# A change to a kernel

A Trainium2 kernel in raw Bass. Each change is traced through the code before it is run; then its result is given, and at the end why.

## The inputs

From the reference program:

~~~python
D_MODEL = 1024
BATCH = 1
SEQ = 256
DEPTH = 2
DEC_BATCH = 8
DEC_SEQ = 8
PAST_LEN = 1024
PAGE_SIZE = 128
H_A = 6
H_B = 6
H_C = 4
N_HEADS_TOT = H_A + H_B + H_C
D_HEAD = D_MODEL // N_HEADS_TOT
D_MIX = N_HEADS_TOT * D_HEAD
D_C = D_HEAD // 2
H_IDX = 8
D_IDX = D_HEAD
TOPK_MAX = 256
DIL_CFG = ((128, 1), (512, 4), (2048, 16))
A_WIN = 2048
N_BUCKETS = 32
MAX_DIST = 128
D_FF = 4 * D_MODEL
Q_BLOCK = 128
DN_ALPHA = (2 * DEPTH) ** 0.25
DN_BETA = (8 * DEPTH) ** -0.25
LN_EPS = 1e-5
PROJ_SIZES = (H_A * D_HEAD, H_A * D_HEAD, H_A * D_HEAD,
              H_B * D_HEAD, H_B * D_HEAD, H_B * D_HEAD,
              H_IDX * D_IDX, D_IDX, H_IDX,
              H_C * 2 * D_C, H_C * 2 * D_C, H_C * 2 * D_C)
N_IN = sum(PROJ_SIZES)
kernel_name = 'hybrid_dilated_dsa_diff_decoder'
~~~

The reference program's inputs, by name, type and shape:

~~~text
x_prompt: float32 [1, 256, 1024]
x_sample: float32 [8, 8, 1024]
cache_a_k: float32 [2, 8, 1024, 6, 64]
cache_a_v: float32 [2, 8, 1024, 6, 64]
cache_b_k: float32 [2, 80, 128, 6, 64]
cache_b_v: float32 [2, 80, 128, 6, 64]
cache_b_ik: float32 [2, 80, 128, 64]
cache_c_k: float32 [2, 80, 128, 4, 2, 32]
cache_c_v: float32 [2, 80, 128, 4, 64]
page_table: int32 [8, 8]
c_prompt: float32 [1, 1024]
c_sample: float32 [8, 1024]
rel_bias: float32 [32, 16]
w_ada_mix: float32 [2, 1024, 3072]
b_ada_mix: float32 [2, 3072]
w_in: float32 [2, 1024, 3656]
lam: float32 [2, 4, 32]
subln_g: float32 [2, 64]
w_o: float32 [2, 1024, 1024]
ln1_g: float32 [2, 1024]
ln1_b: float32 [2, 1024]
w_ada_mlp: float32 [2, 1024, 3072]
b_ada_mlp: float32 [2, 3072]
w_up: float32 [2, 1024, 4096]
w_down: float32 [2, 4096, 1024]
ln2_g: float32 [2, 1024]
ln2_b: float32 [2, 1024]
~~~

## The kernel

This version passes the check below. Parts that the changes do not touch are left out, as marked.

~~~python
import math
from contextlib import ExitStack
import numpy as np
import concourse.bass as bass
from concourse import mybir
F32 = mybir.dt.float32
BF16 = mybir.dt.bfloat16
I32 = mybir.dt.int32
ALU = mybir.AluOpType
ACT = mybir.ActivationFunctionType
AX_X = mybir.AxisListType.X
ds = bass.ds
P = 128
# ... lines 14 to 16 left out
TP = 256
NB = 8
NT = 8
TS = NB * NT
T = TP + TS
PAST = 1024
L = PAST + NT
# ... lines 24 to 26 left out
HA = HB = 6
HC = 4
HI = 8
H = HA + HB + HC
# ... lines 31 to 34 left out
TOPK_P = min(256, TP // 4)
TOPK_S = min(256, L // 4)
# ... lines 37 to 46 left out
RING = 4
# ... lines 48 to 55 left out
def some(kind, l, first, last):
    return [(kind, l, i) for i in range(first, last)]
def weave(dense, ada):
    out, taken = [], 0
    for n, d in enumerate(dense):
# ... lines 61 to 68 left out
MADE_AT = {m: n for n, m in enumerate(MADE)}
BESIDE = [(some("mix", 0, 16, ADA_T) if l == 0 else []) + some("mlp", l, 0, 16) for l in range(DEPTH)]
GAP = [some("mlp", l, 16, 20) for l in range(DEPTH)]
GAP2 = [some("mix", l + 1, 20, ADA_T) if l + 1 < DEPTH else [] for l in range(DEPTH)]
def mlp_tiles(l):
    dense = some("up", l, 0, UP_T) + some("down", l, 0, DOWN_T)
    mix = some("mix", l + 1, 0, 20) if l + 1 < DEPTH else []
    return dense[:4] + weave(dense[4:8], some("mlp", l, 20, ADA_T)) + weave(dense[8:60], mix) + dense[60:]
def proj_tiles(l):
    dense = [("feat", l, m) for m in FEATS] + some("v", l, 0, V_T)
    return dense[:1] + weave(dense[1:13], BESIDE[l]) + dense[13:]
START = [2, 1]
DOTS = [{6: 2, 7: 2, 8: 3, 9: 3, 10: 3, 11: 3}, {5: 2, 6: 2, 7: 2, 8: 2, 9: 2, 10: 3, 11: 3}]
def dots_behind(l, n):
    upto = [sum(c for m, c in DOTS[l].items() if m < x) for x in (n, n + 1)]
    return range(*upto)
FIRST = [t for q in (0, 2, 1, 3) for t in some("mix", 0, 4 * q, 4 * q + 4)]
INDEX = [[("feat", l, m) for m in INDEXED] for l in range(DEPTH)]
PROJ = [proj_tiles(l) for l in range(DEPTH)]
MID = [[("feat", l, m) for m in LATE] for l in range(DEPTH)]
MIXOUT = [some("wo", l, 0, WO_T) for l in range(DEPTH)]
MLP = [mlp_tiles(l) for l in range(DEPTH)]
STREAM = FIRST + [t for l in range(DEPTH) for t in (*(INDEX[l] if l == 0 else []), *PROJ[l], *MID[l], *MIXOUT[l], *GAP[l],
                                                    *MLP[l][4:], *GAP2[l])]
PLACE = {t: n for n, t in enumerate(STREAM)}
# ... lines 94 to 99 stand in the diff
ROW = 1024
K_AT, CK_AT, CV_AT, V_AT_ = 0, NPG * 384, NPG * 512, NPG * 640
SLOT = NPG * ROW
CHECKED = "every page number was checked where the indexer's keys of the first layer were loaded"
UNITS = 2 * NB
ITEMS = 16
PAGES = NPG * 16
PAIRS = NB // 2
P_ADA, P_LN, P_SUB, P_NLAM, P_COEF = 0, 48, 80, 81, 82
NPAR = 83
AT_O = [0, 1, 2, 4, 5, 6, 3, 7]
class Signal:
    def __init__(self, sem, per, depth=0, each=1):
        self.sem, self.per, self.each, self.spare = sem, per, each, depth * each
    def done(self, l, n):
        return (l * self.per + n + 1) * self.each + self.spare
    def free(self, l, n):
        return (l * self.per + n + 1) * self.each
class Unit:
    def __init__(self, n):
        self.n, self.b, self.s, self.second = n, n % NB, n % 2, n >= NB
        self.q, self.k, self.qc, self.kc = (QB, KB, QC + 1, KC + 1) if self.second else (QA, KA, QC, KC)
        self.v, self.vc = (VB, VC + P) if self.second else (VA, VC)
        self.o = 4 if self.second else 0
SLOTS = [*([n] for n in range(13)), [13, 14], [15], [ITEMS]]
def item(n):
    qt, g = n % 2, (6, 0, 1, 2, 7, 3, 4, 5)[n // 2]
    return qt, g, (P if qt == 0 else TP), (2 if g < 6 else 4)
def repeat(ap, n):
    return bass.AP(ap.tensor, ap.offset, [*[list(x) for x in ap.ap], [0, n]])
def program(nc, a, out):
    ctx = ExitStack()
    with ctx:
        def sb(name, shape, dt=F32):
            return ctx.enter_context(nc.sbuf_tensor(name, shape, dt))
        def sem(name):
            return ctx.enter_context(nc.semaphore(name))
        xT = sb("xT", [P, KD, T])
        hT = sb("hT", [P, KD, T])
        oT = sb("oT", [P, KD, T])
        zT = sb("zT", [P, NZ, T])
        vp = sb("vp", [P, 2, D])
        vs = sb("vs", [P, D])
        pbias = sb("pbias", [P, H, TP])
        sbias = [sb(f"sbias{e}", [P, L]) for e in range(2)]
        ring = sb("ring", [P, RING, KD, P])
        wkibuf = sb("wki", [P, KD * (P + HI)])
        wki = wkibuf[:, :].rearrange("p (k m) -> p k m", k=KD)
        acc = wkibuf[:, 0:2 * T].rearrange("p (e t) -> p e t", e=2)
        big = sb("big", [P, 2 * SLOT])
        kv = big[:, :].rearrange("p (s w) -> p s w", s=2)
        k_in, v_in = ([kv[:, s, at:at + A_W].rearrange("p (j w) -> p j w", j=NPG) for s in range(2)] for at in (K_AT, V_AT_))
        ck_in, cv_in = ([kv[:, s, at:at + NPG * P].rearrange("p (j w) -> p j w", j=NPG) for s in range(2)]
                        for at in (CK_AT, CV_AT))
        uT = big[:, 0:FF // P * T].rearrange("p (m t) -> p m t", t=T)
# ... lines 155 to 161 stand in the diff
        rnew = sb("rnew", [P, PAIRS * NT])
        S = sb("S", [P, 2, L])
        znew = sb("znew", [P, 2 * (TS - NT) + NT])
        ptbuf = sb("ptbuf", [P, 9 * P])
        PT = ptbuf[:, :].rearrange("p (j r) -> p j r", j=9)
        osb = sb("osb", [P, P])
        workbuf = sb("workbuf", [P, L])
        work = workbuf[0:TS, :]
        ahead = [x.rearrange("p (k m) -> p k m", k=KD)
                 for m in range(6) for x in (big[:, KD * P * (4 + m):KD * P * (5 + m)],
                                             zT[:, :, :].rearrange("p z t -> p (z t)")[:, KD * P * m:KD * P * (m + 1)])]
        spare = [big[:, FF // P * T + KD * P * m:FF // P * T + KD * P * (m + 1)].rearrange("p (k m) -> p k m", k=KD)
                 for m in range(4)]
        index = [x.rearrange("p (k m) -> p k m", k=KD)
                 for whole in (oT[:, :, :].rearrange("p k t -> p (k t)"), vp[:, :, :].rearrange("p e d -> p (e d)"))
                 for x in (whole[:, 0:KD * P], whole[:, KD * P:2 * KD * P])]
        ik = [x[:, 0:PAST].rearrange("p (j w) -> p j w", j=NPG)
              for x in (*(big[:, FF // P * T + PAST * s:FF // P * T + PAST * s + PAST] for s in range(6)),
                        workbuf, ptbuf)]
        sel = sb("sel", [P, L], BF16)
        psc = sb("psc", [P, 384])
        psel = sb("psel", [P, 384], BF16)
        adaT = sb("adaT", [P, 2 * DEPTH, 24, NCOND])
        par_all = sb("par_all", [P, DEPTH, NPAR])
        gain = sb("gain", [P, KD, NCOND])
        shift = sb("shift", [P, KD, NCOND])
        sq = sb("sq", [P, 2, T])
        rstd = sb("rstd", [P, T])
        tmp = sq[:, 0, :]
        ident = sb("ident", [P, P])
        ident16 = sb("ident16", [P, P], BF16)
        onesd = sb("onesd", [P, P])
        oneshd = sb("oneshd", [P, P])
        zscale = sb("zscale", [P, NZ])
        cT = sb("cT", [P, KD, NCOND])
        sgm = sb("sgm", [P, KD, NCOND])
        cz = sb("cz", [P, KD, G])
        relb = sb("relb", [34, H])
        rep = sb("rep", [HI, 2 * HI * NT])
        tmask = sb("tmask", [2 * HI * NT, TS])
        selB = sb("selB", [P, NB, G], BF16)
        turnO = sb("turnO", [P, 4 * 2 * NT])
        ismap1 = sb("ismap1", [P, 2])
        epsc = sb("epsc", [P, 1])
        smask = sb("smask", [TS, NT])
        lamb = S[:, 0, 0:DEPTH * 4 * DC].rearrange("p (l a d) -> p l a d", l=DEPTH, a=4)
        lp = S[:, 1, 0:DEPTH * 2 * DC].rearrange("p (e d) -> p e d", d=DC)
        ls = sb("ls", [P, DEPTH * 2])
        cmask = sb("cmask", [P, TP])
        ptab = sb("ptab", [1, NB * NPG], I32)
        wiq = sb("wiq", [P, 2, HI])
        m8 = sb("m8", [P, 2, 8])
        mx = sb("mx", [P, 2, 4])
        nmx = sb("nmx", [P, 2, 4])
        sm = sb("sm", [P, 2, 4])
# ... lines 217 to 223 stand in the diff
        ld_cond = sem("ld_cond")
        ld_begin = sem("ld_begin")
        ld_first = sem("ld_first")
        ld_x = sem("ld_x")
        ld_const = sem("ld_const")
        ld_w = [sem(f"ld_w{s}") for s in range(RING)]
        ld_ahead = [sem(f"ld_ahead{m}") for m in range(6)]
        ld_up = [sem(f"ld_up{m}") for m in range(4)]
        ld_index = [sem(f"ld_index{m}") for m in range(4)]
        ld_wki = sem("ld_wki")
        ld_ik = [sem(f"ld_ik{b}") for b in range(NB)]
        ld_k = [sem(f"ld_k{s}") for s in range(2)]
        ld_v = [sem(f"ld_v{s}") for s in range(2)]
        ld_ck = [sem(f"ld_ck{s}") for s in range(2)]
        ld_cv = [sem(f"ld_cv{s}") for s in range(2)]
        ld_dist = sem("ld_dist")
        st_dist = sem("st_dist")
        st_a = sem("st_a")
        st_state = sem("st_state")
        st_y = sem("st_y")
        zeroed = sem("zeroed")
        dist_ps = sem("dist_ps")
        dist_sb = sem("dist_sb")
        sig_exp = sem("sig_exp")
        silu_done = sem("silu_done")
        lam_sum = sem("lam_sum")
        lam_exp = sem("lam_exp")
        tile_used = sem("tile_used")
        ada_row = sem("ada_row")
        ada_tp = sem("ada_tp")
        ada_set = sem("ada_set")
        h_prompt = Signal(sem("h_prompt"), 2 * KD)
        h_sample = Signal(sem("h_sample"), 2 * KD)
        v_set = Signal(sem("v_set"), 8)
        z_ps = Signal(sem("z_ps"), 1)
        z_set = Signal(sem("z_set"), NZ, 2)
        wi_ps = Signal(sem("wi_ps"), 1)
        wi_set = Signal(sem("wi_set"), 1)
        pd_ps = Signal(sem("pd_ps"), 2 * HI)
        pd_relu = Signal(sem("pd_relu"), 2 * HI, 2)
        pd_acc = Signal(sem("pd_acc"), 2 * HI, 4)
        psel_set = Signal(sem("psel_set"), 1)
        qi_set = Signal(sem("qi_set"), 1)
        sn_ps = Signal(sem("sn_ps"), 1)
        sn_relu = Signal(sem("sn_relu"), 1)
        sd_ps = Signal(sem("sd_ps"), PAIRS)
        sd_relu = Signal(sem("sd_relu"), PAIRS, 1)
        sc_ps = Signal(sem("sc_ps"), PAIRS, 2)
        sc_sum = Signal(sem("sc_sum"), 1)
# ... lines 273 to 302 left out
        ln_msq = Signal(sem("ln_msq"), 2)
        ln_var = Signal(sem("ln_var"), 2)
        ln_std = Signal(sem("ln_std"), 2)
        ln_n = Signal(sem("ln_n"), 2 * KD)
        ln_x = Signal(sem("ln_x"), 2 * KD, 1)
        index_ps = sem("index_ps")
        ln_mean = sem("ln_mean")
        ln_less = sem("ln_less")
        ln_y = sem("ln_y")
        up_ps = Signal(sem("up_ps"), 4)
        up_relu = Signal(sem("up_relu"), FF // P, 2)
        up_set = Signal(sem("up_set"), FF // P, 2)
        block = ctx.enter_context(nc.Block())
        begin = [(ident[:], a["ident"]), (par_all[:, :, 0:P_NLAM], a["params"])]
        first = [(relb[0:32, :], a["rel_bias"]), (relb[32:34, :], a["relrows"]), (onehot, a["onehot"]),
                 (ptab[:], a["page_table"]), (S[:, 0, 0:DEPTH * 4 * DC], a["lam"].to_broadcast([P, DEPTH * 4 * DC])),
                 (ismap1[:], a["ismap1"]), (zscale[:], a["zscale"])]
        consts = [(ident16[:], a["ident16"]), (onesd[:], a["onesd"]), (oneshd[:], a["oneshd"]),
                  (rep[:], a["rep"]), (tmask[:], a["tmask"]), (selB[0:TS], a["selB"]),
                  (turnO[3 * G:, 6 * NT:], a["sumC"][0:G, 0:2 * NT]), (cmask[:], a["cmask"]), (smask[:], a["smask"])]
        N_BEGIN = 16 * len(begin)
        N_FIRST = 16 * len(first)
        N_CONST = 16 * len(consts)
        N_DIST = 16 * (HA + HB + 2 * HC + P // REP)
        UNIT = [Unit(n) for n in range(UNITS)]
        def used(t):
# ... lines 329 to 336 stand in the diff
            return bank[1 - n % 2]
        def late_bank(i):
            return bank[5 if i else 3]
        def gn_bank(c):
            return bank[(4, 2)[c]]
        def v_bank(g, tt):
            return (0, 1, 5, 6)[2 * g + tt]
        def up_bank(m):
            return bank[(5, 6, 0, 1)[m] if m < 4 else 6 + m % 2]
        def wo_bank(m):
            return bank[(5, 6, 0, 1)[m % 4]]
        def less_bank(k):
            return bank[k]
        def mean_bank(j):
            return bank[(2, 0)[j]]
        def square_bank(j):
            return bank[(7, 1)[j]]
        def ada_group(t):
            kind, l, i = t
            q = i // 4
            if kind == "mix" and l == 0 and q in (1, 2):
                q = 3 - q
            return 12 * l + (6 if kind == "mlp" else 0) + q
        def ring_at(t):
            n = PLACE[t]
# ... lines 362 to 366 left out
        def _(sp):
            def load(t):
                kind, l, i = t
                n, r = PLACE[t], ring_at(t)
                if RING <= r < 2 * RING:
                    sp.wait_ge(tile_used, r - RING + 1)
                elif r >= RING:
                    sp.wait_ge(tile_used, n - RING + 1)
                sp.dma_start(ring[:, r % RING].rearrange("p k m -> p (k m)"),
                             a["tiles"][l * TILES + AT[kind] + i]).then_inc(ld_w[r % RING], 16)
            def load_ahead(m):
                kind, l, i = FIRST[RING + m]
                sp.dma_start(ahead[m].rearrange("p k m -> p (k m)"), a["tiles"][l * TILES + AT[kind] + i]
                             ).then_inc(ld_ahead[m // 2], 16)
            def copy_cache(l, n):
                b, p0 = n // 4, 32 * (n % 4)
                sp.dma_start(out["cache_a"][l * NB + b, p0:p0 + 32, :],
                             a["cache_a"][l * NB + b, p0:p0 + 32, :]).then_inc(st_a, 16)
            def pages(b, why=None):
                sp.sem_inc(passed, 1)
                _, at = nc.values_load_multi_w_load_instructions(ptab[0:1, ds(b * NPG, NPG)], [mybir.EngineType.SP],
                                                                 min_val=0, max_val=N_PHYS - 1,
                                                                 skip_runtime_bounds_check_because=why)
                return at
            def load_pages(l, at, pool, w0, dst, signal, which=range(NPG)):
                for j in which:
                    sp.dma_start(dst[:, j, :], pool[ds(at[j] + l * N_PHYS, 1), :, w0:w0 + dst.shape[2]]
                                 .rearrange("o p w -> (o p) w")).then_inc(signal, 16)
            def load_ik(l, b):
                load_pages(l, pages(b, CHECKED if l else None), a["pool_ik"], 0, ik[b], ld_ik[b])
            def load_a(l, u, half, *fours):
                for e in fours:
                    n, at = A_W // 2, (K_AT, V_AT_)[half]
                    sp.dma_start(kv[:, u.s, at + n * e:at + n * e + n],
                                 a["cache_a"][l * NB + u.b, :, half * A_W + n * e:half * A_W + n * e + n]
                                 ).then_inc((ld_k, ld_v)[half][u.s], 16)
            def load_b(l, u, at, half):
                load_pages(l, at, a["pool_bv" if half else "pool_bk"], 0, (k_in, v_in)[half][u.s], (ld_k, ld_v)[half][u.s])
# ... lines 405 to 411 stand in the diff
                    at = G * (h // 2) + NT * (h % 2)
                    sp.dma_start(sbias[e][at:at + NT, :],
                                 bass.AP(dist_s.tensor, n * row + NT - 1, [[NDIST - 1, NT], [1, L]])).then_inc(ld_dist, 16)
                elif n < HA + HB + 2 * HC:
                    r = n - HA - HB
                    at = 3 * G + r % HC * NT
                    sp.dma_start(sbias[r // HC][at:at + NT, :],
                                 bass.AP(dist_s.tensor, (HA + HB + r // 2) * row + NT - 1, [[NDIST - 1, NT], [1, L]])
                                 ).then_inc(ld_dist, 16)
# ... lines 421 to 427 stand in the diff
                load(t)
            for m in range(4):
                load_ahead(m)
            sp.dma_start(xT[:], a["x"]).then_inc(ld_x, 16)
            for t in INDEX[0]:
                load(t)
            for m in range(4, 12):
                load_ahead(m)
            for l in range(DEPTH):
                if l:
                    sp.wait_ge(ln_n.sem, ln_n.done(l - 1, 2 * KD - 1))
                sp.dma_start(wkibuf[:], a["wki"][l].rearrange("p k m -> p (k m)")).then_inc(ld_wki, 16)
                if l == 0:
                    sp.wait_ge(ld_first, N_FIRST)
                    for b in range(2):
                        load_ik(l, b)
                at, d = None, 0
                for n, t in enumerate(PROJ[l]):
                    load(t)
# ... lines 447 to 453 stand in the diff
                        continue
                    if d in (2, 3):
                        load_a(l, UNIT[0], 0, d - 2)
                    if d in (4, 5):
                        load_a(l, UNIT[0], 1, d - 4)
                    if d in (6, 7):
                        at = pages(0, CHECKED) if d == 6 else at
                        load_c(l, UNIT[0], at, d - 6)
                    if d in (9, 10):
                        if d == 9:
                            sp.wait_ge(sd_ps.sem, sd_ps.done(l, PAIRS - 1))
                        load_a(l, UNIT[1], 0, d - 9)
                    if d in (11, 12):
                        load_a(l, UNIT[1], 1, d - 11)
                    if d in (13, 14):
                        at = pages(1, CHECKED) if d == 13 else at
                        load_c(l, UNIT[1], at, d - 13)
                    d += 1
                for t in MID[l][:RING - 1]:
                    load(t)
                def load_keys(u, at):
                    if u.second:
                        load_b(l, u, at, 0)
                    else:
                        load_a(l, u, 0, 0, 1)
                        load_c(l, u, at, 0)
                at = pages(2, CHECKED)
                sp.wait_ge(u_s.sem, u_s.done(l, 0))
                load_keys(UNIT[2], at)
                for u in UNIT[:-2]:
                    then, after = UNIT[u.n + 2], UNIT[u.n + 3] if u.n + 3 < UNITS else None
                    at, was = pages(after.b, CHECKED) if after else None, at
                    if after:
                        sp.wait_ge(u_s.sem, u_s.done(l, u.n + 1))
# ... lines 488 to 490 left out
                    sp.wait_ge(u_o.sem, u_o.done(l, u.n))
# ... lines 492 to 498 left out
                sp.wait_ge(u_o.sem, u_o.done(l, UNITS - 1))
                for m in range(4):
                    sp.dma_start(spare[m].rearrange("p k m -> p (k m)"), a["tiles"][l * TILES + UP_AT + m]
# ... lines 502 to 505 left out
                for t in MLP[l][4:]:
                    load(t)
                    if t[0] == "up" or t[0] == "down":
                        if d == 8:
                            sp.wait_ge(up_ps.sem, up_ps.done(l, 3))
# ... lines 511 to 514 left out
                        if d == 28:
                            sp.wait_ge(v_set.sem, v_set.done(l, 7))
                            sp.dma_start(out["vs"][l], vs[0:TS, :]).then_inc(st_state, 16)
                        if d == 30:
                            sp.dma_start(out["vp"][l], vp[:]).then_inc(st_state, 16)
                        if d == 34:
                            sp.wait_ge(z_set.sem, z_set.done(l, NZ - 1))
                            sp.dma_start(out["z"][l], zT[:, KA:KI + 1, :]).then_inc(st_state, 16)
                        if l + 1 < DEPTH and d in (48, 50, 52, 54):
                            if d == 52:
                                sp.wait_ge(st_state, 48 * l + 48)
                            m = d // 2 - 24
                            sp.dma_start(index[m].rearrange("p k m -> p (k m)"),
# ... lines 528 to 533 left out
            for k in range(1, KD, 2):
                if k < 6:
                    sp.wait_ge(ln_x.sem, ln_x.done(DEPTH - 1, KD + k))
                else:
                    sp.wait_ge(ln_y, 2)
                sp.dma_start(out["y"][:, k - 1:k + 1, :], xT[:, k - 1:k + 1, :]).then_inc(st_y, 16)
            sp.wait_ge(st_y, KD // 2 * 16)
            sp.wait_ge(st_a, DEPTH * 4 * NB * 16)
            sp.wait_ge(st_state, 48 * DEPTH)
        @block.gpsimd
        def _(pool):
# ... lines 545 to 552 left out
            def modulate_sample(scale, add, k):
                hs = hT[:, k, TP:T].rearrange("p (b t) -> p b t", t=NT)
                pool.tensor_tensor(hs, xT[:, k, TP:T].rearrange("p (b t) -> p b t", t=NT),
# ... lines 556 to 559 left out
            for k in range(0, KD, 2):
                if k % 4 == 0:
                    pool.wait_ge(ada_set, 2 + k // 2)
                hs = hT[:, k:k + 2, TP:T].rearrange("p k (b t) -> p k b t", t=NT)
                pool.tensor_tensor(hs, xT[:, k:k + 2, TP:T].rearrange("p k (b t) -> p k b t", t=NT),
# ... lines 565 to 567 left out
            for l in range(DEPTH):
# ... lines 569 to 574 left out
                for half in range(2):
                    q = slice(64 * half, 64 * half + 64)
                    for s in range(2):
                        tokens = zT[q, QI:QI + 4, TP:T].rearrange("p c (i s t) -> p s i c t", s=2, t=NT)
# ... lines 579 to 582 left out
                for u in UNIT:
                    pool.wait_ge(z_set.sem, z_set.done(l, MADE_AT[QB + 2 if u.second else QC]))
                    pool.wait_ge(u_s.sem, u_s.free(l, u.n))
                    t0 = TP + NT * u.b
                    for half in range(2):
                        q = slice(64 * half, 64 * half + 64)
                        first = qs[q, u.s, NT * half:NT * half + NT]
                        pool.tensor_copy(bass.AP(first.tensor, first.offset, [list(first.ap[0]), [G, 3], [1, NT]]),
# ... lines 591 to 597 left out
                for k in range(1, KD):
                    pool.wait_ge(ln_n.sem, ln_n.done(l, k))
                    modulate_sample(gain, shift, k)
        @block.scalar
        def _(act):
            for signal in (z_set, pd_relu, sd_relu, u_tset, up_relu, ln_x):
                act.sem_inc(signal.sem, signal.spare)
            for dst, src in begin:
                act.dma_start(dst, src).then_inc(ld_begin, 16)
            for dst, src in first:
                act.dma_start(dst, src).then_inc(ld_first, 16)
            act.wait_ge(ld_cond, 16)
            act.activation(sgm[:], cT[:], ACT.Exp, scale=-1.0).then_inc(sig_exp, 1)
            def ada_out(t):
                n = ada_group(t)
                act.wait_ge(tile_used, used(t))
                if n:
                    act.wait_ge(ada_tp, n)
                act.activation(adarow[:], bank[3], ACT.Copy).then_inc(ada_row, 1)
            for g in range(4):
                ada_out(FIRST[4 * g + 3])
                if g == 1:
                    act.wait_ge(zeroed, 2)
                    for dst, src in consts:
                        act.dma_start(dst, src).then_inc(ld_const, 16)
# ... lines 623 to 630 stand in the diff
                                                                 [mybir.EngineType.Activation], min_val=0, max_val=N_PHYS - 1,
                                                                 skip_runtime_bounds_check_because=why)
                return at
            def load_ik(b):
                at = pages(b)
                for j in range(NPG):
                    act.dma_start(ik[b][:, j, :], a["pool_ik"][ds(at[j], 1)].rearrange("o p w -> (o p) w")
                                  ).then_inc(ld_ik[b], 16)
            act.wait_ge(ld_first, N_FIRST)
            load_ik(4)
            act.wait_ge(zeroed, 2)
            for l in range(DEPTH):
                if l:
                    act.wait_ge(st_state, 48 * l)
                def feature(m, ps):
                    if l and m in INDEXED:
                        act.wait_ge(index_ps, 4 * l - 4 + INDEXED.index(m) + 1)
                    else:
                        act.wait_ge(tile_used, used(("feat", l, m)))
                    act.activation(zT[:, m, :], ps[:, 0:T], ACT.Copy, scale=zscale[:, m:m + 1]).then_inc(z_set.sem, 1)
                for m in INDEXED:
                    feature(m, in_bank(m - QI))
                act.wait_ge(z_ps.sem, z_ps.done(l, 0))
                for e in range(2):
                    ins = act.activation(zT[DH * e:DH * e + DH, KI, :], bank[0][0:DH, 0:T], ACT.Copy)
# ... lines 656 to 660 left out
                def dots(n):
                    w = P if n < HI else TP
# ... lines 663 to 681 left out
                def exp_unit(u):
                    act.wait_ge(u_logit.sem, u_logit.done(l, u.n))
                    act.activation(znew[:, TS - NT:TS], S[:, 0, PAST:L], ACT.Exp, bias=nmx[:, u.s, 0:1],
# ... lines 685 to 688 left out
                for t in PROJ[l]:
                    kind, _, i = t
                    if kind == "mix" or kind == "mlp":
# ... lines 692 to 694 left out
                    if kind == "feat":
# ... lines 696 to 699 left out
                    if kind == "v" and i == V_T - 2:
                        exp_unit(UNIT[0])
                    if kind == "v" and i % 4 == 3:
# ... lines 703 to 772 left out
                def norm(j):
# ... lines 774 to 783 left out
                    if j == 0 or l + 1 < DEPTH:
                        for k in range(KD):
                            act.wait_ge(ln_n.sem, ln_n.done(l, KD * j + k))
                            act.activation(hT[:, k, 0:TP], xT[:, k, 0:TP], ACT.Identity, scale=gain[:, k, 0:1],
# ... lines 788 to 800 left out
                for t in MLP[l]:
                    kind, _, m = t
                    if kind == "up":
# ... lines 804 to 809 left out
                    elif kind == "down":
# ... lines 811 to 816 left out
        def _(pe):
# ... lines 818 to 844 left out
                    c = 2 * i + kk
                    g = c % 4
                    ins = pe.matmul(bank[3][G * g:G * g + G, :], cz[:, c, :], wide(tile, kk), start=c < 4, stop=c >= 4)
                ins.then_inc(tile_used, 1)
                return n if i == 3 else None
            def ada_turn(n):
                pe.wait_ge(ada_row, n + 1)
                if n:
                    pe.wait_ge(ada_set, n)
                for q in range(4):
                    ins = pe.transpose(bank[4][:, P * q:P * q + P], adarow[:, P * q:P * q + P], ident[:])
                ins.then_inc(ada_tp, 1)
            def sums(l, j):
                pe.wait_ge(ln_acc.sem, ln_acc.done(l, (KD - 1) * (j + 1) - 1))
                pe.matmul(mean_bank(j)[:, 0:T], onesd[:], acc[:, 0, :], start=True, stop=False)
                pe.matmul(square_bank(j)[:, 0:T], onesd[:], acc[:, 1, :], start=True, stop=False)
                pe.wait_ge(res_set.sem, res_set.done(l, KD * j + KD - 1))
                pe.matmul(mean_bank(j)[:, 0:T], onesd[:], xT[:, KD - 1, :], start=False, stop=True).then_inc(ln_m.sem, 1)
                pe.wait_ge(ln_sq.sem, ln_sq.done(l, KD * j + KD - 1))
                pe.matmul(square_bank(j)[:, 0:T], onesd[:], sq[:, (KD - 1) % 2, :], start=False, stop=True
                          ).then_inc(ln_mm.sem, 1)
            def part_of_queries(m, t, ks):
                s = slot_of(t)
                for k in ks:
                    if m == 0:
# ... lines 870 to 875 stand in the diff
                if n == 4:
                    pe.wait_ge(ld_begin, N_BEGIN)
                    ada_turn(0)
                if n in (7, 11):
                    ada_turn(n // 4)
                if n == 7:
                    for m, q in enumerate(INDEX[0]):
# ... lines 883 to 890 stand in the diff
                if l == 0:
                    for m, q in enumerate(INDEX[l]):
                        part_of_queries(m, q, range(KD // 2, KD)).then_inc(tile_used, 1)
                else:
                    for m in range(4):
                        pe.wait_ge(ld_index[m], 16 * l)
                    for k in range(KD):
                        h_wait(l, 0, k)
                        for m in range(4):
                            ins = pe.matmul(in_bank(m)[:, 0:T], index[m][:, k, :], hT[:, k, :], start=k == 0, stop=k == KD - 1)
                            if k == KD - 1:
                                ins.then_inc(index_ps, 1)
                pe.wait_ge(ld_wki, 16 * l + 16)
                for k in range(KD):
                    ins = pe.matmul(bank[0][0:KIWI, 0:T], wki[:, k, DH:DH + KIWI], hT[:, k, :], start=k == 0, stop=k == KD - 1)
                ins.then_inc(z_ps.sem, 1)
                def prompt_dots(n):
                    qt, h = n // HI, n % HI
                    w = P if qt == 0 else TP
                    q = slice(64 * (h % 2), 64 * (h % 2) + 64)
                    pe.wait_ge(pd_relu.sem, pd_relu.free(l, n))
                    pe.matmul(bank[5 + n % 2][:, 0:w], zT[q, QI + h // 2, P * qt:P * qt + P], zT[q, KI, 0:w],
                              start=True, stop=True).then_inc(pd_ps.sem, 1)
                def pair_dots(i):
                    for b in (2 * i, 2 * i + 1):
# ... lines 916 to 932 left out
                def beside(n):
                    d = n - START[l]
                    if n == 0:
# ... lines 936 to 942 left out
                        pe.matmul(bank[7][:, 64:128], rep[:], zT[0:HI, WI, TP:T], start=True, stop=True
# ... lines 944 to 949 left out
                    if d == 0:
                        for i in range(PAIRS):
                            for s in range(2):
                                t0 = TP + NT * (2 * i + s)
# ... lines 954 to 973 left out
                def logits(u):
# ... lines 975 to 980 left out
                    t0 = TP + NT * u.b
# ... lines 982 to 1090 left out
                for t in PROJ[l]:
                    kind, _, i = t
                    if kind == "mix" or kind == "mlp":
# ... lines 1094 to 1096 left out
                    if kind == "feat":
# ... lines 1098 to 1102 left out
                    else:
# ... lines 1104 to 1111 left out
                        for kk in range(2):
                            first, last = s + kk == 0, s == 3 and kk == 1
                            for h in range(2):
                                pe.matmul(bank[7][TS * h:TS * h + TS, 0:256], hT[:, 2 * s + kk, TP:T],
# ... lines 1116 to 1127 left out
                    if kind == "v" and i == V_T - 2:
# ... lines 1129 to 1191 left out
                for t in MLP[l][4:]:
                    kind, _, i = t
                    if kind == "up":
                        pe.wait_ge(up_relu.sem, up_relu.free(l, i))
                        chunk(t, up_bank(i), hT)
                    elif kind == "down":
# ... lines 1198 to 1226 left out
        def _(dve):
# ... lines 1228 to 1234 left out
            dve.wait_ge(zeroed, 1)
            dve.tensor_tensor(cz[:, :, 0:NCOND], cT[:], sgm[:], ALU.mult).then_inc(silu_done, 1)
            dve.wait_ge(ld_begin, N_BEGIN)
            def ada_add(t):
                kind, l, i = t
                j, q = (1 if kind == "mlp" else 0), i // 4
                dve.wait_ge(ada_tp, ada_group(t) + 1)
                to = adaT[:, 2 * l + j, 4 * q:4 * q + 4, :]
                groups = bank[4].rearrange("p (c g n) -> p c n g", c=4, g=4)[:, :, 0:NCOND, :]
                b0 = P_ADA + 24 * j + 4 * q
                dve.tensor_reduce(to, groups, AX_X, ALU.add)
                dve.drain()
                bias = repeat(par_all[:, l, b0:b0 + 4], NCOND)
                if q < 2:
                    ins = dve.tensor_tensor(to, to, bias, ALU.add)
                else:
                    ins = dve.scalar_tensor_tensor(to, to, 1.0, bias, ALU.add, ALU.add)
                ins.then_inc(ada_set, 1)
            def first_h(*ks):
                for k in ks:
                    dve.tensor_scalar(hT[:, k, 0:TP], xT[:, k, 0:TP], adaT[:, 0, KD + k, 0:1], adaT[:, 0, k, 0:1],
                                      ALU.mult, ALU.add).then_inc(h_prompt.sem, 1)
            ada_add(FIRST[3])
            ada_add(FIRST[7])
            dve.drain()
            dve.wait_ge(ld_x, 16)
            first_h(0, 1, 2, 3)
            dve.wait_ge(ld_first, N_FIRST)
            dve.tensor_tensor(lp.rearrange("p (l e) d -> p l e d", e=2), lamb[:, :, 0::2, :], lamb[:, :, 1::2, :],
                              ALU.mult)
            dve.drain()
            dve.tensor_reduce(ls[:], lp, AX_X, ALU.add).then_inc(lam_sum, 1)
            ada_add(FIRST[11])
            for c, (u0, u1) in enumerate(DIST):
                dve.wait_ge(dist_ps, c + 1)
                dve.tensor_copy(distb[:, u0:u1], dist_ps_at(c)).then_inc(dist_sb, 1)
            ada_add(FIRST[15])
            dve.drain()
            first_h(4, 5, 6, 7)
            dve.wait_ge(lam_exp, 1)
            for l in range(DEPTH):
                nlam = par_all[:, l, P_NLAM:P_NLAM + 1]
                dve.tensor_tensor(nlam, ls[:, 2 * l + 1:2 * l + 2], ls[:, 2 * l:2 * l + 1], ALU.subtract)
                dve.drain()
                dve.tensor_scalar(nlam, nlam, -LAM_INIT[l], None, ALU.add)
                sub = par_all[:, l, P_SUB:P_SUB + 1]
                dve.tensor_scalar(sub, sub, 1.0 - LAM_INIT[l], None, ALU.mult)
                dve.drain()
                dve.scalar_tensor_tensor(par_all[:, l, P_COEF:P_COEF + 1], nlam, ismap1[:, 0:1], ismap1[:, 1:2],
                                         ALU.mult, ALU.add)
                dve.drain()
                dve.memset(par_all[0:3 * G, l, P_COEF:P_COEF + 1], 1.0)
            dve.wait_ge(zeroed, 2)
            heads = ident[:, 0:3 * G].rearrange("p (c r) -> p c r", r=G)[:, :, 0:2 * NT]
            dve.tensor_copy(turnO[:, 0:6 * NT].rearrange("p (c r) -> p c r", r=2 * NT), heads)
            def residual(l, j, m):
                ps, x = (wo_bank(m) if j == 0 else bank[6 + m % 2]), xT[:, m, :]
                g = adaT[:, 2 * l + j, 2 * KD + m, :]
                dve.tensor_scalar(rstd[:, 0:TP], ps[:, 0:TP], g[:, 0:1], None, ALU.mult)
                dve.tensor_tensor(rstd[:, TP:T].rearrange("p (b t) -> p b t", t=NT),
                                  ps[:, TP:T].rearrange("p (b t) -> p b t", t=NT), repeat(g[:, 1:NCOND], NT), ALU.mult)
# ... lines 1296 to 1316 left out
            def norm(l, j):
# ... lines 1318 to 1324 left out
                def sample_first():
                    hs = hT[:, 0, TP:T].rearrange("p (b t) -> p b t", t=NT)
                    dve.drain()
                    dve.tensor_tensor(hs, xT[:, 0, TP:T].rearrange("p (b t) -> p b t", t=NT),
# ... lines 1329 to 1370 left out
            for l in range(DEPTH):
# ... lines 1372 to 1375 left out
                for e in range(2):
# ... lines 1377 to 1379 left out
                    ins = dve.tensor_tensor(
                        bass.AP(first.tensor, first.offset, [list(first.ap[0]), [TS + 2 * NT, PAIRS], [1, NT]]),
# ... lines 1382 to 1384 left out
                def weigh(n):
                    qt, h = n // HI, n % HI
                    w, at = (P, psel_at[0]) if qt == 0 else (TP, psel_at[1])
                    dve.wait_ge(pd_relu.sem, pd_relu.done(l, n))
                    dve.scalar_tensor_tensor(psc[:, at:at + w], S[:, n % 4 // 2, 256 * (n % 2):256 * (n % 2) + w],
                                             wiq[:, qt, h:h + 1],
                                             cmask[:, TP - w:TP] if h == 0 else psc[:, at:at + w], ALU.mult, ALU.add
                                             ).then_inc(pd_acc.sem, 1)
                    dve.drain()
                blocks = [(psel_at[0], P), (psel_at[1], TP)]
                def prompt_take8():
                    for e, (at, w) in enumerate(blocks):
                        dve.max(m8[:, e, :], psc[:, at:at + w])
                    dve.drain()
                    for e, (at, w) in enumerate(blocks):
                        dve.match_replace(psc[:, at:at + w], m8[:, e, :], psc[:, at:at + w], TAKEN)
                    dve.drain()
                def read_logits(u):
# ... lines 1403 to 1405 left out
                    dve.tensor_tensor_reduce(out=S[:, 0, :], in0=psf[:, 0:L], in1=sbias[u.second][:], scale=1.0,
# ... lines 1407 to 1410 left out
                for t in PROJ[l]:
                    kind, _, i = t
                    if kind == "mix" or kind == "mlp":
                        turned = t if i % 4 == 3 else turned
                        continue
                    if made == START[l] + PAIRS:
# ... lines 1417 to 1419 left out
                        dve.tensor_tensor(work[:, PAST:L], bank[7][0:TS, 256:256 + NT], smask[:], ALU.add
# ... lines 1421 to 1427 left out
                    if kind == "v" and i == V_T - 2:
                        if l == 0:
                            dve.wait_ge(ld_dist, N_DIST)
# ... lines 1431 to 1443 left out
                def place_outputs(u):
                    dve.wait_ge(u_ot.sem, u_ot.done(l, u.n))
                    t0 = TP + NT * u.b
                    for half in range(2):
                        q = slice(64 * half, 64 * half + 64)
                        first = bank[3][q, P + NT * half:P + NT * half + NT]
                        ins = dve.tensor_copy(oT[q, u.o:u.o + 4, t0:t0 + NT],
                                              bass.AP(first.tensor, first.offset, [list(first.ap[0]), [2 * NT, 4], [1, NT]]))
                    ins.then_inc(u_out.sem, 1)
                def item_read(n):
# ... lines 1454 to 1457 left out
                    for m in range(maps):
                        head = 2 * g + m if g < 6 else HA + HB + 2 * (g - 6) + m // 2
                        dve.tensor_tensor_reduce(out=S[:, 1, w * m:w * m + w],
                                                 in0=bank[5 + m % 2][:, w * (m // 2):w * (m // 2) + w],
                                                 in1=pbias[:, head, TP - w:TP], scale=1.0, scalar=-3e38, op0=ALU.add,
# ... lines 1463 to 1562 left out
                for t in MLP[l]:
                    kind, _, i = t
                    if kind == "up":
                        dve.wait_ge(up_relu.sem, up_relu.done(l, i))
                        dve.tensor_tensor(uT[:, i, :], sq[:, i % 2, :], sq[:, i % 2, :], ALU.mult).then_inc(up_set.sem, 1)
                    elif kind == "down":
# ... lines 1569 to 1592 left out
def constants():
    dist = DIST0 - np.arange(NDIST)
    onehot = np.zeros((34, NDIST), np.float32)
    onehot[[bucket(d) for d in dist], np.arange(NDIST)] = 1
    held = np.zeros(NDIST)
# ... lines 1598 to 1601 left out
    relrows = np.zeros((2, H), np.float32)
    relrows[0, :HA] = 1
    relrows[1, HA:] = 1
# ... lines 1605 to 1618 left out
    p, j = np.arange(P)[:, None], np.arange(TP)[None]
# ... lines 1620 to 1630 left out
def kernel(**inputs):
# ... lines 1632 to 1661 left out
    xs = np.concatenate([v["x_prompt"].reshape(TP, D), v["x_sample"].reshape(TS, D)])
# ... lines 1663 to 1677 left out
    for name, x in arrays.items():
        x = np.ascontiguousarray(x)
        feeds[f"in_{name}"] = x
        ins[name] = nc.dram_tensor(f"in_{name}", x.shape, mybir.dt.from_np(x.dtype), kind="ExternalInput").ap()
    outs = {n: nc.dram_tensor(f"out_{n}", s, F32, kind="ExternalOutput").ap() for n, s in shapes.items()}
    program(nc, ins, outs)
    r = run_bass_kernel_spmd(nc, [feeds], core_ids=[0]).results[0]
    got = {n: np.asarray(r[f"out_{n}"]).reshape(s) for n, s in shapes.items()}
# ... lines 1686 to 1688 left out
    vpr = got["vp"].transpose(0, 2, 1, 3).reshape(DEPTH, TP, D)
# ... lines 1690 to 1693 left out
    pr = lambda x, *s: np.ascontiguousarray(x).reshape(DEPTH, 1, TP, *s)
    sm = lambda x, *s: np.ascontiguousarray(x).reshape(DEPTH, NB, NT, *s)
    p, s = slice(0, TP), slice(TP, T)
    new_k = np.concatenate([c_k.reshape(DEPTH, NB, PAST, HA, DH), sm(ka[:, s], HA, DH)], 2)
    new_v = np.concatenate([c_v.reshape(DEPTH, NB, PAST, HA, DH), sm(vsm[..., VA:VB], HA, DH)], 2)
    return (y[p].reshape(1, TP, D).copy(), y[s].reshape(NB, NT, D).copy(),
            pr(ka[:, p], HA, DH), pr(vpr[..., VA:VB], HA, DH), pr(kb[:, p], HB, DH), pr(vpr[..., VB:VC], HB, DH),
            pr(ki[:, p], DH), pr(kc[:, p], HC, 2, DC), pr(vpr[..., VC:], HC, 2 * DC),
            new_k, new_v, sm(kb[:, s], HB, DH), sm(vsm[..., VB:VC], HB, DH), sm(ki[:, s], DH),
            sm(kc[:, s], HC, 2, DC), sm(vsm[..., VC:], HC, 2 * DC))
~~~

## The check

Each version is built for the chip and then run in the instruction-level simulator with its race detector on. The run must end, and the outputs must be finite and agree with the reference within bounds. A version can fail by a data race, a semaphore race, a deadlock, NaN or inf, wrong values, a read of memory that it has not written, or a refusal by the build. The simulator fills memory that was never written with NaN and refuses most reads of bytes that still belong to an earlier tile.

## Change 1, to the kernel above

~~~diff
--- before.py
+++ after.py
@@ -94,6 +94,7 @@
 DIST0 = L - 1
 NDIST = DIST0 + P
 REP = 16
+STORES = REP * H // P
 G = 32
 RC = 2 * G
 A_W = NPG * HA * DH
@@ -155,7 +156,7 @@
         adarow = sb("adarow", [P, 512])
         PTi = adarow
         onehot = big[0:34, 0:NDIST]
-        distb = big[0:H, 2048:2048 + NDIST]
+        distb = big[:, 2048:2048 + NDIST]
         qs = sb("qs", [P, 2, P])
         qi = sb("qi", [P, PAIRS, 2, HI * NT])
         wall = sb("wall", [P, PAIRS, TS])
@@ -217,7 +218,7 @@
         rs = sb("rs", [P, 2, 4])
         mxi, nmxi, smi, rsi = (sb(f"{n}i", [P, 4]) for n in ("mx", "nmx", "sm", "rs"))
         psel_at = [TP, 0]
-        dist_s = nc.dram_tensor("dist_sample", [H, REP, NDIST], F32, kind="Internal").ap()
+        dist_s = nc.dram_tensor("dist_sample", [REP * H, NDIST], F32, kind="Internal").ap()
         psf = ctx.enter_context(nc.psum_tensor("psf", [P, 8 * 512], F32))
         bank = [psf[:, 512 * i:512 * i + 512] for i in range(8)]
         passed = sem("passed")
@@ -329,8 +330,9 @@
             return PLACE[t] + 1
         DIST = ((0, 512), (512, 1024), (1024, NDIST))
         def dist_ps_at(c):
-            p0, (u0, u1) = 32 * (c // 2), DIST[c]
-            return bank[c % 2][p0:p0 + H, 0:u1 - u0]
+            u0, u1 = DIST[c]
+            return bank[c % 2][:, 0:u1 - u0]
+        heads_again = bass.AP(relb[:].tensor, relb[:].offset, [list(relb[:].ap[0]), [0, P // H], [1, H]])
         def in_bank(m):
             return bank[(2, 5, 6, 7)[m]]
         def feat_bank(n):
@@ -405,7 +407,7 @@
             def load_c(l, u, at, half, which=range(NPG)):
                 load_pages(l, at, a["pool_cv" if half else "pool_ck"], P * u.second, (ck_in, cv_in)[half][u.s],
                            (ld_ck, ld_cv)[half][u.s], which)
-            row = REP * NDIST
+            row = NDIST
             def load_bias(n):
                 if n < HA + HB:
                     e, h = n // HA, n % HA
@@ -421,7 +423,7 @@
                 else:
                     p0 = n - HA - HB - 2 * HC
                     sp.dma_start(pbias[p0:P:P // REP],
-                                 bass.AP(dist_s.tensor, DIST0 - P - p0, [[NDIST - P // REP, REP], [row, H], [1, TP]])
+                                 bass.AP(dist_s.tensor, DIST0 - P - p0, [[H * NDIST - P // REP, REP], [row, H], [1, TP]])
                                  ).then_inc(ld_dist, 16)
             sp.dma_start(cT[:], a["cond"]).then_inc(ld_cond, 16)
             for t in FIRST[:RING]:
@@ -447,7 +449,7 @@
                     if l == 0 and n in (3, 5):
                         load_ik(l, 1 + n // 2)
                     if l == 0 and n == 3:
-                        sp.wait_ge(st_dist, 16)
+                        sp.wait_ge(st_dist, 16 * STORES)
                     if l == 0 and 0 <= n - 3 < N_DIST // 16:
                         load_bias(n - 3)
                     if t[0] == "mix" or t[0] == "mlp":
@@ -623,8 +625,8 @@
                     act.wait_ge(lam_sum, 1)
                     act.activation(ls[:], ls[:], ACT.Exp).then_inc(lam_exp, 1)
             act.wait_ge(dist_sb, 3)
-            act.dma_start(dist_s, bass.AP(distb.tensor, distb.offset,
-                          [list(distb.ap[0]), [0, REP], [1, NDIST]])).then_inc(st_dist, 16)
+            for e in range(STORES):
+                act.dma_start(dist_s[P * e:P * e + P, :], distb).then_inc(st_dist, 16)
             def pages(b, why=None):
                 act.sem_inc(passed, 1)
                 _, at = nc.values_load_multi_w_load_instructions(ptab[0:1, ds(b * NPG, NPG)],
@@ -870,6 +872,9 @@
                         h_wait(0, 0, k)
                     ins = pe.matmul(in_bank(m)[:, 0:T], ring[:, s, k, :], hT[:, k, :], start=k == 0, stop=k == KD - 1)
                 return ins
+            def dist_rows(c):
+                u0, u1 = DIST[c]
+                pe.matmul(dist_ps_at(c), heads_again, big[0:34, u0:u1], start=True, stop=True).then_inc(dist_ps, 1)
             pe.wait_ge(silu_done, 1)
             for n, t in enumerate(FIRST):
                 ada_tile(t)
@@ -883,8 +888,10 @@
                         part_of_queries(m, q, range(KD // 2))
                 if n == 11:
                     pe.wait_ge(ld_first, N_FIRST)
-                    for c, (u0, u1) in enumerate(DIST):
-                        pe.matmul(dist_ps_at(c), relb[:], big[0:34, u0:u1], start=True, stop=True).then_inc(dist_ps, 1)
+                    for c in range(2):
+                        dist_rows(c)
+            pe.wait_ge(dist_sb, 1)
+            dist_rows(2)
             ada_turn(3)
             pe.wait_ge(zeroed, 2)
             for l in range(DEPTH):
~~~

### Trace

1. The hunks, in order.
 - `STORES = REP * H // P` = 16*16/128 = 2.
 - `distb` grows from 16 to 128 partitions of `big`, columns 2048 to 3206.
 - `dist_s` changes from `[H, REP, NDIST]` to `[REP * H, NDIST]`, that is `[256, 1159]`.
 - `dist_ps_at` returns all 128 partitions of bank 0, 1, 0 for c = 0, 1, 2. `heads_again` is a repeated view of `relb`.
 - `row` goes from `REP * NDIST` to `NDIST`.
 - The outer step of the `pbias` load becomes `H * NDIST - P // REP`.
 - SP waits for `st_dist` at 32 instead of 16.
 - ACT issues two plain stores instead of one with a zero step.
 - PE gains `dist_rows`. Chunks 0 and 1 stay at n == 11, and chunk 2 moves behind `pe.wait_ge(dist_sb, 1)` after the loop.

2. Sizes. L = 1024 + 8 = 1032, DIST0 = 1031, NDIST = 1159. The chunks are 512, 512 and 135 wide, so each output fits the 512 fp32 columns of a bank. The `distb` columns are still 1159 wide inside `big`, so no SBUF is added. Internal DRAM stays at 256*1159 elements.

3. Is `heads_again` a legal and right operand? `relb` is `[34, H]`. The view is `[[row,34],[0,8],[1,16]]`: 34 partitions from dim 0, then 8*16 = 128 columns. Column p is head p % 16. The stationary operand has K = 34 and M = 128, and the moving operand is `big[0:34, u0:u1]`, also on 34 partitions from 0. The later dims stay within the row. `relb` and `onehot` are filled by `first`, and PE waits `ld_first` at n == 11. The output partition p therefore holds the bias row of head p % 16. Closed by the view itself.

4. PSUM reuse. Chunks 0 and 2 formerly stood in bank 0 on partitions 0 to 15 and 32 to 47. Now both use all 128 partitions of bank 0. Can chunk 2 overwrite chunk 0 before it is read, or collide with its read? DVE does `dve.wait_ge(dist_ps, c + 1)` then `dve.tensor_copy(distb[:, u0:u1], dist_ps_at(c)).then_inc(dist_sb, 1)`. PE issues chunk 2 only after `dist_sb` >= 1, the completion of the bank 0 read. While DVE reads bank 1, PE writes bank 0, a different bank. The other users at that time are `ada_tile` in bank 3, `ada_turn` in bank 4 and the queries in `in_bank`, banks 2, 5, 6, 7. The first later use of bank 0, `pe.matmul(bank[0][0:KIWI, 0:T], ...)`, is in the layer loop after `ada_turn(3)`. That turn waits `ada_row` 4 and `ada_set` 3, which alone does not cover the read of chunk 2. However the matmul reads `hT[:, k, :]`, whose k = 4 to 7 parts follow on DVE after the copies, and `part_of_queries` on k = 4 to 7 calls `h_wait`. DVE reaches `first_h(4, ...)` only after `dve.drain()`, which follows all three copies. Closed.

5. Can the new wait deadlock? The DVE order is `ada_add(FIRST[3])`, `ada_add(FIRST[7])`, `first_h`, the lambda sums, `ada_add(FIRST[11])`, then the copies. `ada_add(FIRST[11])` needs `ada_group` + 1: i // 4 = 1, swapped to 2, so `ada_tp` >= 3. PE issues `ada_turn(2)` at n == 11, before the chunks, and it needs `ada_row` 3 and `ada_set` 2, neither of which needs `dist_sb`. DVE then finds `dist_ps` 1 and 2 and raises `dist_sb`. PE passes the wait, issues chunk 2, and DVE raises `dist_sb` to 3. `ada_turn(3)` needs `ada_set` 3, which came from `ada_add(FIRST[11])`. ACT waits `dist_sb` 3 after its g loop, so `ada_row` 4 is already out. No cycle.

6. The stores. ACT issues e = 0 into rows 0 to 127 and e = 1 into rows 128 to 255. Both read `distb` and write disjoint rows. Row r holds head r % 16, because 128 is a multiple of 16; in other words row = 16 * copy + head. Each DMA raises `st_dist` by 16, and SP waits `16 * STORES` = 32. The Trainium skill says two DMAs that share a semaphore make intermediate values meaningless; the full total of both is the only value waited on here. Closed.

7. Other writers of `big` over `distb`. `ahead` uses columns from 1024*4 = 4096 up, and `ik` from 32*320 = 10240 up. `load_a` of unit 0 starts at d == 2 over columns 0 to 1535 and 1536 to 3071, so its second half meets `distb`. It is on SP, as is the `st_dist` wait at n == 3. `weave` is partly left out, but 24 ada tiles lie beside 12 dense ones, and the column range of `distb` is the same as before. No new exposure in time is shown by the printed lines.

8. The `pbias` load. Old layout: row = 16 * head + copy, with copy step NDIST and head step `REP * NDIST`. New: copy step `H * NDIST`, less 8, and head step `NDIST`. For p0 = 0, copy 0, head 0 the start is 1031 - 128 = 903. For copy 15 it is 15*16*1159 + 903 - 120 = row 240, column 783. Column 783 + 255 = 1038 is below 1159. The largest, 903 + 255 = 1158, is the last column. Each copy lands on partition p0 + 8 * copy with the right head. Right in the new layout.

9. The `sbias` loads, next to the changed `row`. The printed line outside every hunk is `bass.AP(dist_s.tensor, n * row + NT - 1, [[NDIST - 1, NT], [1, L]])`. Does its outer step still reach a copy of the same head? In the old layout, n * 16 * 1159 + 7 + t * 1158 is row 16n + t, column 7 - t, which is copy t of head n. In the new layout n * 1159 + 7 + t * 1158 is row n + t, column 7 - t.
 - n = 0: t = 0 reads head 0, t = 1 reads head 1, t = 7 reads head 7.
 - n = 5: t = 1 reads head 6.
 - n = 11: t = 7 reads row 18, head 2 of copy 1.
 The same head needs a step of `H * NDIST - 1`, and the diff gives that kind of step only to `pbias`.

10. The C branch has the same `[[NDIST - 1, NT], [1, L]]` with start `(HA + HB + r // 2) * row + NT - 1`. For r = 0, t = 4 reads row 16, head 0. For r = 7, t = 7 reads row 22, head 6. All rows are below 256 and stored before the wait, so there is no unwritten or out-of-bounds read.

11. Does that matter to the outputs? `sbias[u.second][:]` is added to every sample unit's logits in `tensor_tensor_reduce(out=S[:, 0, :], in0=psf[:, 0:L], in1=sbias[u.second][:], ...)`. Only token t = 0 of each sample keeps its own head's bias; tokens 1 to 7 take another head's learned bias. `relrows[0, :HA] = 1` and `relrows[1, HA:] = 1` also give the A heads a different row of `onehot` from the rest, so head 5 at t = 1 takes the B rule and B heads at t high enough take the C heads. C heads wrap to A rules. The column offset 7 - t is unchanged, so distance masking by column stays aligned. The values are finite table entries, so the softmax stays finite and the result is wrong.

12. Weighing. The PSUM reuse, the new wait, the two stores and the `pbias` load all close. The `sbias` loads certainly fetch rows of heads n + t on every schedule. They are ordered, written and in bounds, so no race or bad read comes before them. A build refusal of the zero-step stationary view is only a slight possibility. The forecast is finite but wrong sample outputs.

Verdict before the run: it gives wrong values (chance of passing: 3 in 100).

### Result

The version was refused by the build.

~~~text
AssertionError: matmul: the stationary operand (lhsT) lowers to [[16, 34], [0, 8], [1, 16]], which must be a [K, M] pattern with exactly one free dimension (got 3 dims including the partition dim); slice or rearrange lhsT so its free dims merge (the compiler back end: "RHS AP can only have one free dimension")
  line 1690, in kernel: program(nc, ins, outs)
  line 818, in program: @block.tensor
  line 892, in _: dist_rows(c)
  line 877, in dist_rows: pe.matmul(dist_ps_at(c), heads_again, big[0:34, u0:u1], start=True, stop=True).then_inc(dist_ps, 1)
~~~

## Trying a fix

The build refuses `lhsT` = [[16, 34], [0, 8], [1, 16]]: 34 partitions at row pitch 16, then two free dims where a stationary operand may have one. The change's `heads_again` line makes that view, and `dist_rows` passes it. Steps 0 and 1 cannot merge, so step 3 closed wrongly. The repair supplies eight real copies, 8 * 16 = 128 contiguous columns. Loads in `first` do so under the existing `N_FIRST` wait; `big` columns 1920 to 2047, between `onehot` and `distb`, hold them without more SBUF. The refusal hides the fault of steps 9 and 10: at both `sbias` loads `NDIST - 1` steps to another head. With copies 16 rows apart, `H * NDIST - 1` keeps the head.

~~~diff
--- before.py
+++ after.py
@@ -198,5 +198,5 @@
         sgm = sb("sgm", [P, KD, NCOND])
         cz = sb("cz", [P, KD, G])
-        relb = sb("relb", [34, H])
+        relb = big[0:34, 2048 - P:2048]
         rep = sb("rep", [HI, 2 * HI * NT])
         tmask = sb("tmask", [2 * HI * NT, TS])
@@ -316,5 +316,6 @@
         block = ctx.enter_context(nc.Block())
         begin = [(ident[:], a["ident"]), (par_all[:, :, 0:P_NLAM], a["params"])]
-        first = [(relb[0:32, :], a["rel_bias"]), (relb[32:34, :], a["relrows"]), (onehot, a["onehot"]),
+        first = [*((relb[0:32, H * e:H * e + H], a["rel_bias"]) for e in range(P // H)),
+                 *((relb[32:34, H * e:H * e + H], a["relrows"]) for e in range(P // H)), (onehot, a["onehot"]),
                  (ptab[:], a["page_table"]), (S[:, 0, 0:DEPTH * 4 * DC], a["lam"].to_broadcast([P, DEPTH * 4 * DC])),
                  (ismap1[:], a["ismap1"]), (zscale[:], a["zscale"])]
@@ -333,5 +334,4 @@
             u0, u1 = DIST[c]
             return bank[c % 2][:, 0:u1 - u0]
-        heads_again = bass.AP(relb[:].tensor, relb[:].offset, [list(relb[:].ap[0]), [0, P // H], [1, H]])
         def in_bank(m):
             return bank[(2, 5, 6, 7)[m]]
@@ -414,10 +414,10 @@
                     at = G * (h // 2) + NT * (h % 2)
                     sp.dma_start(sbias[e][at:at + NT, :],
-                                 bass.AP(dist_s.tensor, n * row + NT - 1, [[NDIST - 1, NT], [1, L]])).then_inc(ld_dist, 16)
+                                 bass.AP(dist_s.tensor, n * row + NT - 1, [[H * NDIST - 1, NT], [1, L]])).then_inc(ld_dist, 16)
                 elif n < HA + HB + 2 * HC:
                     r = n - HA - HB
                     at = 3 * G + r % HC * NT
                     sp.dma_start(sbias[r // HC][at:at + NT, :],
-                                 bass.AP(dist_s.tensor, (HA + HB + r // 2) * row + NT - 1, [[NDIST - 1, NT], [1, L]])
+                                 bass.AP(dist_s.tensor, (HA + HB + r // 2) * row + NT - 1, [[H * NDIST - 1, NT], [1, L]])
                                  ).then_inc(ld_dist, 16)
                 else:
@@ -875,5 +875,5 @@
             def dist_rows(c):
                 u0, u1 = DIST[c]
-                pe.matmul(dist_ps_at(c), heads_again, big[0:34, u0:u1], start=True, stop=True).then_inc(dist_ps, 1)
+                pe.matmul(dist_ps_at(c), relb, big[0:34, u0:u1], start=True, stop=True).then_inc(dist_ps, 1)
             pe.wait_ge(silu_done, 1)
             for n, t in enumerate(FIRST):
~~~

The stationary operand becomes 34 partitions by 128 contiguous columns, so one free dim remains. `N_FIRST` follows `len(first)`, now 21 transfers, and every wait on `ld_first` uses it. Both `sbias` steps now reach copy t of the same head, at most row 127. The new columns are overwritten by `load_a`, as `distb` is, behind `st_dist`. The remaining risk is a left-out line that touches these columns or `relb`; a pass is likely. Chance of passing: 86 in 100.

The patched version passed the check.

The pass confirms that the build takes the copied operand and that the outputs agree; the patched version was not run on a chip. It cures the fault and keeps the change's 128 partitions and two stores. The price is 14 more small transfers in `first`. The `sbias` steps were not run apart from the operand, so no run tests that hunk alone; the recount of rows supports it.

## Why change 1 failed

The rule comes from the message: a matmul's stationary operand, leaving aside the DoubleRow perf modes, must lower to the partition dim plus exactly one free dim. Two free dims, each longer than one element, merge only if the outer step equals inner step times inner count, and the 0 outside the 1 here fails that. Before the change, `relb[:]` was passed, whose single free dim satisfied the rule. The `sbias` steps are a separate fault, and their wrong values were never run.

On a chip. The build refuses this version, so no program exists and nothing reaches a chip.

The trace in hindsight. Step 3 took a total of 128 columns as enough, without asking whether the matmul's stationary side takes two free dims that cannot merge. The view that the step wrote out already showed two free dims, with steps 0 and 1. Step 12 then kept the refusal as "only a slight possibility" and gave no ground for ranking it low, though a refusal by the build precedes any value.

Steps 9 and 10 recount correctly, and the patched version changes both of those loads; that fault could show only after the build.

Step 7 is thin: `load_c` of unit 0 starts at column 3072 and also meets `distb`, which ends at column 3206. The step also leans on "No new exposure" instead of closing the order. The printed loop closes it for `distb`: `d` counts a subset of the tiles that `n` counts, so `d` is at most `n`, and the loads from `d` = 3 on come after the `st_dist` wait at `n` = 3.

To carry over. When a matmul's stationary operand becomes a view with more than one free dim, check that these dims merge into one. A repeat by a zero step outside a row of unit step does not merge, so the right element count is not enough.
